# A change to a kernel

A Trainium2 kernel in raw Bass. Each change is traced through the code before it is run; then its result is given, and at the end why.

## The inputs

From the reference program:

~~~python
D_MODEL = 2048
BATCH = 1
SEQ = 512
DEPTH = 1
CHUNK = 64
N_PREV_CHUNKS = 8
BAND = N_PREV_CHUNKS + 1
REL_CLIP = 128
A_HEADS = 8
A_HEAD_DIM = 128
A_WIDTH = A_HEADS * A_HEAD_DIM
LRU_WIDTH = 512
LRU_BLOCKS = 8
LRU_BLOCK_DIM = LRU_WIDTH // LRU_BLOCKS
CONV_WIDTH = 4
LRU_C = 8.0
N_MEM = 256
C_HEADS = 4
C_HEAD_DIM = 128
C_WIDTH = C_HEADS * C_HEAD_DIM
MIX_WIDTH = A_WIDTH + LRU_WIDTH + C_WIDTH
IN_WIDTH = 3 * A_WIDTH + 2 * LRU_WIDTH + C_WIDTH
N_BRANCHES = 3
PEER_HEADS = 8
N_KEYS = 128
N_EXPERTS = N_KEYS * N_KEYS
PEER_QDIM = 256
PEER_HALF = PEER_QDIM // 2
PEER_TOPK = 16
TOK_BLOCK = 128
EPS = 1e-6
NEG = -1e30
kernel_name = "hybrid_chunk_attn_rglru_memxattn_peer"
~~~

The reference program's inputs, by name, type and shape:

~~~text
x: float32 [1, 512, 2048]
mem: float32 [1, 256, 2048]
norm1_g: float32 [2048]
w_in: float32 [2048, 4608]
attn_q_norm_g: float32 [128]
attn_k_norm_g: float32 [128]
rel_bias: float32 [8, 257]
conv_w: float32 [4, 512]
conv_b: float32 [512]
lru_wa: float32 [8, 64, 64]
lru_ba: float32 [512]
lru_wx: float32 [8, 64, 64]
lru_bx: float32 [512]
lru_lambda: float32 [512]
mem_norm_g: float32 [2048]
w_mem_kv: float32 [2048, 1024]
xq_norm_g: float32 [128]
xk_norm_g: float32 [128]
w_gate: float32 [2048, 6144]
b_gate: float32 [6144]
w_branch: float32 [2048, 2048]
w_o: float32 [2048, 2048]
norm2_g: float32 [2048]
w_peer_q: float32 [2048, 2048]
peer_keys: float32 [8, 2, 128, 128]
peer_u: float32 [16384, 2048]
peer_v: float32 [16384, 2048]
~~~

## The kernel

This version passes the check below. Parts that the changes do not touch are left out, as marked.

~~~python
from contextlib import ExitStack
import concourse.bass as bass
import numpy as np
from concourse import mybir
F32 = mybir.dt.float32
U32 = mybir.dt.uint32
F32R = mybir.dt.float32r
ALU = mybir.AluOpType
ACT = mybir.ActivationFunctionType
AX_X = mybir.AxisListType.X
P = 128
D = 2048
KC = D // P
S = 512
TT = S // P
# ... lines 16 to 18 left out
HA = 8
HC = 4
DH = 128
LC = 4
# ... lines 23 to 26 left out
PH = 8
NKEYS = 128
TOPK = 16
JG = 8
NG = NKEYS // JG
ND = S - P
TG = TT - 1
TB = 32
NTB = ND // TB
HT = TB // 4
PAIRS = PH * TOPK
# ... lines 38 to 41 left out
SLOTS = 4
# ... lines 43 to 49 left out
T_WO = T_MIX + 4 * KC
T_PQ = T_WO + KC
S_QK = T_QK - T_LRU
# ... lines 53 to 59 stand in the diff
    def loop(self, turn, per, first=0):
        self.start, self.n, self.turn, self.per = self.start + self.n - first * per, 0, turn, per
# ... lines 62 to 68 left out
    def wait(self, n=None):
        n = self.start + (self.n if n is None else n)
        self.eng.wait_ge(self.sem, n if self.turn is None else self.turn * self.per + n)
def hybrid_block(nc, x_t, mem_t, g1, g2, gmem, head_g, w_memk, w_memv, w_qk, w_lru_in, w_v, rel_rev,
                 lru_w, lru_vec, w_mix, b_gate, w_o, w_pq, keys, w_exp, u_rows, v_rows, out_t):
    ctx = ExitStack()
    with ctx:
        def sb(name, shape, dt=F32):
            return ctx.enter_context(nc.sbuf_tensor(name, shape, dt))
        def sem(name):
            return ctx.enter_context(nc.semaphore(name))
        ones = sb("ones", [P, P])
        ident = sb("ident", [P, P])
        iota = sb("iota", [P, P])
# ... lines 83 to 93 left out
        QM, KV, QC, GL, XL = 0, 4096, 12288, 14336, 16384
        MK, MV, TZ, Z = 18448, 19472, 20496, 22544
        base = -(-nc.sbuf_base // 64) * 64
        def place(name, kib, dims, dt=F32):
            return nc.alloc_sbuf_tensor_at(name, [P, *dims], dt, offset=base + int(kib * 1024))
        xT = place("xT", 0, [KC, S])
        hT = place("hT", 32, [KC, S])
        ring = [place(f"ring{i}", 64 + 8 * i, [16, P]) for i in range(SLOTS)]
# ... lines 102 to 107 left out
        mix_lo = [place("mix_lo_a", 96, [HA, S], F32R), place("mix_lo_b", 152, [LC, S], F32R),
                  place("mix_lo_c", 144, [HC, S], F32R)]
        w_hi = [place(f"w_hi{i}", 80 + 16 * i, [16, P], F32R) for i in range(2)]
        w_lo = [place(f"w_lo{i}", 88 + 16 * i, [16, P], F32R) for i in range(2)]
        h_hi = place("h_hi", 32, [KC, S], F32R)
# ... lines 113 to 127 stand in the diff
        g_act = place("g_act", 202, [PAIRS])
        g_col = [place(f"g_col{i}", 202.5 + i / 16, [1], U32) for i in range(2)]
        ident_r = place("ident_r", 203, [P], F32R)
        def at(offset, *dims):
            n = int(np.prod(dims))
# ... lines 133 to 173 left out
        qp = at(GL, SLOTS, S)
        sc = at(XL, SLOTS, TT, NKEYS)
# ... lines 176 to 185 left out
        route = at(TZ, 3, TT, PH, TOPK)
        gmx = at(MV, TT * PH)
        gsum = at(MV + 32, TT * PH)
        grec = at(MV + 64, TT * PH)
        routeT = at(XL, 3, ND)
        bank = [ctx.enter_context(nc.psum_tensor(f"bank{i}", [P, S], F32)) for i in range(8)]
# ... lines 192 to 197 stand in the diff
        const_made = sem("const_made")
        mem_sq, x_sq = sem("mem_sq"), sem("x_sq")
# ... lines 200 to 234 left out
        h2_ready = sem("h2_ready")
        h2_made, h2_hi = sem("h2_made"), sem("h2_hi")
        raw_in = [sem(f"raw_in{i}") for i in range(2)]
        split_hi, split_lo = sem("split_hi"), sem("split_lo")
        keys_in, pq_copied, pq_scores, sc_copied, sc_free = (
            sem("keys_in"), sem("pq_copied"), sem("pq_scores"), sem("sc_copied"), sem("sc_free"))
        g_shift, g_exp, route_ok, route_tr, route_copied = (
            sem("g_shift"), sem("g_exp"), sem("route_ok"), sem("route_tr"), sem("route_copied"))
        ident_ok, tok_mm, tok_copied = sem("ident_ok"), sem("tok_mm"), sem("tok_copied")
        acc_zero, gath_col, gath_free, gath_gelu, gath_act = (
# ... lines 245 to 256 stand in the diff
        def band_s(e, q):
            return s_sb[e][:, s_at[q]:s_at[q + 1]]
# ... lines 259 to 272 left out
        block = ctx.enter_context(nc.Block())
        @block.sync
        def _(sync):
            def load(tile, src):
                if tile >= SLOTS:
                    sync.wait_ge(tile_done, tile - SLOTS + 1)
                slot = ring[tile % SLOTS][:, :, :].rearrange("p a b -> p (a b)")
                sync.dma_start(slot, src).then_inc(slot_in[tile % SLOTS], 16)
            def row(w, n):
                return w[bass.ds(n, 1)].rearrange("a p n -> p (a n)")
# ... lines 283 to 308 left out
            sync.wait_ge(tile_done, T_WO - 1)
# ... lines 310 to 312 left out
            def load_raw(m, src):
                sync.wait_ge(split_lo, m - 1)
                sync.dma_start(ring[m_slot][:, :, :].rearrange("p a b -> p (a b)"), src).then_inc(raw_in[m_slot], 16)
# ... lines 316 to 349 stand in the diff
                sync.dma_start(out_t[:, 4 * b:4 * b + 4, ND:], xT[:, 4 * b:4 * b + 4, ND:]).then_inc(out_done, 16)
            sync.wait_ge(out_done, 16 * 8)
        @block.gpsimd
        def _(pool):
            nc.gpsimd.memset(ident[:, :], 0.0).then_inc(pool_step, 1)
# ... lines 355 to 361 left out
            def low_part(slot, number):
                for q in range(4):
                    part = slice(4 * q, 4 * q + 4)
# ... lines 365 to 396 left out
            def add_square(c):
# ... lines 398 to 400 left out
                nc.gpsimd.tensor_tensor(sqx, xk, xk, ALU.mult).then_inc(x2_sq, 1)
                pool.wait_ge(x2_sq, c + 1)
                nc.gpsimd.tensor_tensor(sumsq, sumsq, sqx, ALU.add).then_inc(x2_sum, 1)
            with pool.Fori(0, KC // 2 - 1) as t:
                for k in range(2):
                    low_part(1 - k, 2 * t + S_WO + 1 + k)
                    add_square(2 * t + k)
# ... lines 408 to 414 stand in the diff
                                            ALU.subtract).then_inc(split_lo, 1)
            def gather(number, rows, t):
                for b in range(2):
                    pool.wait_ge(gath_free, 2 * t + b + 1 + number * PAIRS)
                    nc.gpsimd.tensor_copy(g_col[b][:, :], g_idx[:, bass.ds(2 * t + b, 1)]).then_inc(gath_col, 1)
                    pool.wait_ge(gath_col, 2 * t + b + 1 + number * PAIRS)
# ... lines 421 to 445 stand in the diff
        @block.scalar
        def _(act_e):
            def f(out, in_, func=ACT.Copy, **kw):
                return nc.scalar.activation(out, in_, func, **kw)
            for dst, src in ((vecs[:, 0:KC], g1), (vecs[:, KC:2 * KC], g2), (vecs[:, 2 * KC:], gmem),
                             (hgain[:, :], head_g), (bgate[:, :], b_gate), (lvec[:, :, :], lru_vec)):
                act_e.dma_start(dst, src).then_inc(vec_in, 16)
# ... lines 453 to 611 left out
            def high(n, b, free):
                act_e.wait_ge(raw_in[b], 16 * (n // 2) + 16)
                if free:
                    act_e.wait_ge(tile_done, n + T_PQ - 1)
                f(w_hi[b][:, :, :], ring[b][:, :, :]).then_inc(split_hi, 1)
            act_e.wait_ge(tile_done, T_PQ)
            high(0, 0, False)
            act_e.wait_ge(norm_ss, 3)
            f(rt2, bank[6][:, :], ACT.Sqrt, scale=1.0 / D, bias=eps[:, 0:1]).then_inc(norm_rt, 1)
            for c in range(KC):
                act_e.wait_ge(h2_made, c + 1)
                f(h_hi[:, c, :], h2[c % 2]).then_inc(h2_hi, 1)
# ... lines 624 to 694 stand in the diff
            st = Steps(dve, dve_step)
# ... lines 696 to 904 left out
            with dve.Fori(0, PH // 2) as t:
                st.loop(t, 2 * (15 * TT + 12))
                for e in range(2):
# ... lines 908 to 929 left out
                    for which, src in ((0, ires), (1, jres), (2, fv)):
                        dst = route[:, which, :, bass.ds(2 * t + e, 1), :].rearrange("p m a k -> p m (a k)")
# ... lines 932 to 934 left out
            gv = route[:, 2, :, :, :].rearrange("p m h k -> p (m h) k")
            step(v.reduce_max(gmx, gv, AX_X))
            v.tensor_tensor(gv, gv, gmx.unsqueeze(2).to_broadcast([P, TT * PH, TOPK]), ALU.subtract).then_inc(g_shift, 1)
            dve.wait_ge(g_exp, 1)
            step(v.reduce_sum(gsum, gv, AX_X))
            step(v.reciprocal(grec, gsum))
            v.tensor_tensor(gv, gv, grec.unsqueeze(2).to_broadcast([P, TT * PH, TOPK]), ALU.mult).then_inc(route_ok, 1)
# ... lines 942 to 1023 stand in the diff
                                bank[b][:, :].rearrange("p (a n) -> p a n", a=4), ALU.add).then_inc(tail_added, 1)
        @block.tensor
        def _(pe):
            def mm(out, lhsT, rhs, start=True, stop=True):
                return nc.tensor.matmul(out, lhsT, rhs, start=start, stop=stop)
# ... lines 1029 to 1069 left out
            def split_mm(out, wh, wl, rh, rl, start, stop):
                mm(out, wh, rh, start=start, stop=False)
                mm(out, wh, rl, start=False, stop=False)
                return mm(out, wl, rh, start=False, stop=stop)
# ... lines 1074 to 1172 left out
            with pe.Fori(0, KC) as c:
# ... lines 1174 to 1178 left out
                first = (0, HA, HA + LC, KC)
# ... lines 1180 to 1193 left out
            mm(bank[6][:, :], ones[:, :], sumsq).then_inc(norm_ss, 1)
            pe.wait_ge(keys_in, 16)
            def scores(n, k):
                pe.wait_ge(pq_copied, n + 1)
                for m in range(TT):
# ... lines 1199 to 1281 stand in the diff
                if c % 4 == 3:
                    ins.then_inc(tail_tr, 1)
def stationary(w):
    k, n = w.shape
    return np.ascontiguousarray(w.reshape(k // P, P, n // P, P).transpose(2, 1, 0, 3)).reshape(n // P, P, -1)
# ... lines 1287 to 1292 left out
def layout(a):
# ... lines 1294 to 1303 left out
    return {
# ... lines 1305 to 1308 left out
        "w_qk": np.concatenate([stationary(w_in[:, :2 * qkv]), stationary(w_in[:, xq0:])]),
        "w_lru_in": stationary(w_in[:, lru0:xq0]), "w_v": moving(w_in[:, 2 * qkv:lru0]),
        "rel_rev": np.ascontiguousarray(a["rel_bias"][:, ::-1]), "lru_w": np.ascontiguousarray(lru_w),
        "lru_vec": np.ascontiguousarray(lru_vec.reshape(8, LC, P).transpose(2, 0, 1)),
# ... lines 1313 to 1319 stand in the diff
    import concourse.bacc as bacc
    from concourse.bass_utils import run_bass_kernel_spmd
    nc = bacc.Bacc("TRN2", target_bir_lowering=False, num_devices=1)
    arrays = {n: np.ascontiguousarray(v) for n, v in layout({n: np.asarray(v) for n, v in inputs.items()}).items()}
# ... lines 1324 to 1329 left out
~~~

## The check

Each version is built for the chip and then run in the instruction-level simulator with its race detector on. The run must end, and the outputs must be finite and agree with the reference within bounds. A version can fail by a data race, a semaphore race, a deadlock, NaN or inf, wrong values, a read of memory that it has not written, or a refusal by the build. The simulator fills memory that was never written with NaN and refuses most reads of bytes that still belong to an earlier tile.

## Change 1, to the kernel above

~~~diff
--- before.py
+++ after.py
@@ -53,7 +53,15 @@
 S_V = T_V - T_LRU
 S_MIX = T_MIX - T_LRU
 S_WO = T_WO - T_LRU
-T_EXP = T_PQ + 2 * PH
+LAG = 4
+R_U1 = 3 * PH
+R_TAB = R_U1 + JG
+R_V = R_TAB + 2 * JG
+TOK_AFTER, ROUTE_AFTER = 4, 6
+BANK_U = (2, 3)
+R_TAIL = R_V + 2 * JG * (NG - LAG)
+R_END = R_TAIL + JG * LAG
+E_R = 2 * PH
 class Steps:
     def __init__(self, eng, sem):
         self.eng, self.sem, self.start, self.n, self.turn, self.per = eng, sem, 0, 0, None, 0
@@ -113,15 +121,16 @@
         h_lo = place("h_lo", 112, [KC, S], F32R)
         h_tok = place("h_tok", 32, [KC, S])[:, :, ND:]
         g_acc = place("g_acc", 112, [KC, S])[:, :, ND:]
-        wt = [place(f"wt{i}", 80 + 16 * i, [NKEYS, TB]) for i in range(2)]
-        ohA = [place(f"ohA{i}", 165 + 4 * i, [HT, P]) for i in range(2)]
-        ohB = [place(f"ohB{i}", (156, 173, 177)[i], [HT, P]) for i in range(3)]
-        gel_first = place("gel_first", 144, [JG, ND])
-        act_hi = place("act_hi", 144, [JG, ND], F32R)
-        act_lo = place("act_lo", 156, [JG, ND], F32R)
-        wg = place("wg", 168, [NTB, JG, TB])
-        gel = [place(f"gel{i}", 180 + 1.5 * i, [ND]) for i in range(2)]
-        grow = [place(f"grow{i}", 183 + 8 * i, [D]) for i in range(2)]
+        ohA = [place("ohA", 112, [KC, S])[:, HT * i:HT * i + HT, ND:] for i in range(2)]
+        ohB = [place(f"ohB{i}", 180.5 + 4 * i, [HT, P]) for i in range(4)]
+        wt = [place(f"wt{i}", (144, 164.5)[i], [NKEYS, TB]) for i in range(2)]
+        act_hi = [place("act_hi", 144, [JG, ND], F32R)[:, :, :], place("act_hi2", 32, [KC, S], F32R)[:, 0:JG, 0:ND]]
+        act_lo = [place("act_lo", 156, [JG, ND], F32R)[:, :, :], place("act_lo2", 32, [KC, S], F32R)[:, JG:, 0:ND]]
+        act_in = [place("act_in", 156, [JG, ND])[:, :, :], place("act_in2", 32, [KC, S])[:, JG:, 0:ND]]
+        wg = [place("wg", 168, [NTB, JG * TB])[:, :, :], place("wg2", 112, [KC, S])[:, 0:NTB, 0:JG * TB]]
+        grow = [place(f"grow{i}", 180 + 8 * i, [D]) for i in range(2)]
+        gel = [place(f"gel{i}", 196.5 + 1.5 * i, [ND]) for i in range(2)]
+        rst = [place(f"rst{i}", 199.5 + 0.375 * i, [3, TB]) for i in range(2)]
         g_idx = place("g_idx", 200.5, [PAIRS], U32)
         g_w = place("g_w", 201, [PAIRS])
         g_dot = place("g_dot", 201.5, [PAIRS])
@@ -192,6 +201,7 @@
         t_ps = [bank[4][:, :], bank[5][:, 0:3 * P], bank[6][:, 0:2 * P], bank[5][:, 3 * P:]]
         rel_dram = nc.dram_tensor("rel_ext", [P, HA, EXT], F32)
         table_dram = nc.dram_tensor("tables", [NTB, P, NKEYS * TB], F32).ap()
+        gel_dram = nc.dram_tensor("gelus", [NKEYS, P, ND], F32).ap()
         slot_in = [sem(f"slot_in{i}") for i in range(SLOTS)]
         tile_done = sem("tile_done")
         mem_in, x_in, vec_in = [sem(f"mem_in{i}") for i in range(4)], [sem(f"x_in{i}") for i in range(4)], sem("vec_in")
@@ -245,12 +255,12 @@
             sem("acc_zero"), sem("gath_col"), sem("gath_free"), sem("gath_gelu"), sem("gath_act"))
         gath_in = [sem(f"gath_in{i}") for i in range(2)]
         tail_tr, tail_added = sem("tail_tr"), sem("tail_added")
-        first_weighed, first_hi = sem("first_weighed"), sem("first_hi")
-        oh_a, oh_j, oh_b = sem("oh_a"), sem("oh_j"), sem("oh_b")
+        oh_i, oh_a, oh_b = sem("oh_i"), sem("oh_a"), sem("oh_b")
         tab_mm, tab_copied = sem("tab_mm"), sem("tab_copied")
         tab_out = [sem(f"tab_out{i}") for i in range(2)]
-        wg_in, u_gelu, act_part, act_ok, y_added = (
-            sem("wg_in"), sem("u_gelu"), sem("act_part"), sem("act_ok"), sem("y_added"))
+        gel_out = [sem(f"gel_out{i}") for i in range(2)]
+        wg_in, act_raw = [sem(f"wg_in{i}") for i in range(2)], [sem(f"act_raw{i}") for i in range(2)]
+        u_gelu, act_part, act_ok, y_added = sem("u_gelu"), sem("act_part"), sem("act_ok"), sem("y_added")
         out_done = sem("out_done")
         wait_held, pool_held = sem("wait_held"), sem("pool_held")
         dve_step, pool_step = sem("dve_step"), sem("pool_step")
@@ -316,34 +326,104 @@
             for m_slot in range(2):
                 sync.wait_ge(quarter_lo, 4 * (S_WO + KC - 1 + m_slot))
                 sync.dma_start(ring[m_slot][:, :, :].rearrange("p a b -> p (a b)"), w_pq[m_slot]).then_inc(raw_in[m_slot], 16)
-            with sync.Fori(1, PH) as t:
-                for m_slot in range(2):
-                    load_raw(2 * t + m_slot, row(w_pq, 2 * t + m_slot))
-            for q in range(JG + 2):
-                m_slot = q % 2
-                load_raw(2 * PH + q, w_exp[q])
-            with sync.Fori(0, NTB // 2) as t:
+            def load_tile(n, src, slot):
+                sync.wait_ge(split_lo, n - 1)
+                sync.dma_start(ring[slot][:, :, :].rearrange("p a b -> p (a b)"), src).then_inc(raw_in[slot], 16)
+            def load_expert(n, slot):
+                load_tile(n, row(w_exp, n - E_R), slot)
+            def store_gelu(e, b):
+                sync.wait_ge(u_gelu, e + 1)
+                sync.dma_start(gel_dram[bass.ds(e, 1)].rearrange("a p n -> p (a n)"), gel[b][:, :]).then_inc(gel_out[b], 16)
+            def query_loads(t, first, last):
+                for k in range(6):
+                    if k == 0 and not first:
+                        store_gelu(2 * t - 1, 1)
+                    if k == 3:
+                        store_gelu(2 * t, 0)
+                    n, slot = 6 * t + k + 3, (k + 3) % 2
+                    if k < 2:
+                        load_tile(n, row(w_pq, 4 * t + k + 2), slot)
+                    elif k == 2:
+                        load_tile(n, row(w_exp, 2 * t + 1), slot)
+                    elif last:
+                        load_expert(n, slot)
+                    elif k < 5:
+                        load_tile(n, row(w_pq, 4 * t + k + 1), slot)
+                    else:
+                        load_tile(n, row(w_exp, 2 * t + 2), slot)
+            load_tile(2, w_exp[0], 0)
+            query_loads(0, True, False)
+            with sync.Fori(1, PH // 2 - 1) as t:
+                query_loads(t, False, False)
+            query_loads(PH // 2 - 1, False, True)
+            def store_and_load(n, b):
+                store_gelu(n - E_R - 1, (b + 1) % 2)
+                load_expert(n + 3, (b + 1) % 2)
+            with sync.Fori(0, JG // 2) as t:
                 for b in range(2):
-                    sync.wait_ge(tab_copied, 16 * t + 8 * b + 8)
-                    sync.dma_start(table_dram[bass.ds(2 * t + b, 1)].rearrange("a p n -> p (a n)"),
-                                   wt[b][:, :, :].rearrange("p a b -> p (a b)")).then_inc(tab_out[b], 16)
-            def load_tables(g):
-                sync.dma_start(wg[:, :, :, :].rearrange("p a b c -> p a (b c)"),
-                               table_dram[:, :, bass.ds(JG * TB * g, JG * TB)].rearrange("t p n -> p t n")
-                               ).then_inc(wg_in, 16)
-            for q in range(JG + 2, 16):
-                m_slot = q % 2
-                load_raw(2 * PH + q, w_exp[q])
+                    store_and_load(2 * t + b + R_U1, b)
+            def store_table(block, b):
+                sync.wait_ge(tab_copied, 8 * block + 8)
+                sync.dma_start(table_dram[bass.ds(block, 1)].rearrange("a p n -> p (a n)"),
+                               wt[b][:, :, :].rearrange("p a b -> p (a b)")).then_inc(tab_out[b], 16)
+            def table_block(t, b, first):
+                n = 2 * t + b + R_TAB
+                store_gelu(n - E_R - 1, (b + 1) % 2)
+                if not first:
+                    store_table(2 * t + b - 1, (b + 1) % 2)
+                load_expert(n + 3, (b + 1) % 2)
+            table_block(0, 0, True)
+            table_block(0, 1, False)
+            with sync.Fori(1, NTB // 2) as t:
+                for b in range(2):
+                    table_block(t, b, False)
+            def load_weights(g, a):
+                sync.dma_start(wg[a], table_dram[:, :, bass.ds(JG * TB * g, JG * TB)].rearrange("t p n -> p t n")
+                               ).then_inc(wg_in[a], 16)
+            def load_gelus(g, a):
+                for b in range(2):
+                    sync.wait_ge(gel_out[b], 64 * g + 64)
+                sync.dma_start(act_in[a], gel_dram[bass.ds(JG * g, JG)].rearrange("j p n -> p j n")).then_inc(act_raw[a], 16)
+            n = R_TAB + NTB
+            store_gelu(n - E_R - 1, 1)
+            store_table(NTB - 1, 1)
+            load_expert(n + 3, 1)
             for b in range(2):
                 sync.wait_ge(tab_out[b], 16 * (NTB // 2))
-            with sync.Fori(1, NG) as g:
-                sync.wait_ge(act_ok, JG * g)
-                load_tables(g)
-                for q in range(16):
-                    m_slot = q % 2
-                    load_raw(16 * g + 2 * PH + q, row(w_exp, 16 * g + q))
+            load_weights(0, 0)
+            load_gelus(0, 0)
+            for n in range(R_TAB + NTB + 1, R_V):
+                store_gelu(n - E_R - 1, (n + 1) % 2)
+                load_expert(n + 3, (n + 1) % 2)
+            with sync.Fori(0, NG - LAG) as g:
+                for q in range(2 * JG):
+                    n = 2 * JG * g + q + R_V
+                    if q == 0:
+                        store_gelu(JG * g + JG * LAG - 1, 1)
+                    if q > JG:
+                        store_gelu(JG * g + JG * LAG + q - JG - 1, (q + 1) % 2)
+                    if q == 2:
+                        sync.wait_ge(act_ok, JG * g + JG)
+                        load_weights(g + 1, 0)
+                    if q == JG:
+                        sync.wait_ge(tile_done, 2 * JG * g + T_PQ + R_V + JG)
+                        load_gelus(g + 1, 0)
+                    load_expert(n + 3, (q + 1) % 2)
+            for k in range(LAG):
+                for q in range(JG):
+                    n = R_TAIL + JG * k + q
+                    if q == 0:
+                        if k == 0:
+                            store_gelu(NKEYS - 1, 1)
+                        if k < LAG - 1:
+                            sync.wait_ge(act_ok, JG * (NG - LAG + k + 1))
+                            sync.wait_ge(tile_done, T_PQ + n)
+                            load_weights(NG - LAG + k + 1, (k + 1) % 2)
+                            load_gelus(NG - LAG + k + 1, (k + 1) % 2)
+                    if n + 3 < R_END:
+                        load_expert(n + 3, (n + 3) % 2)
             for b in range(4):
-                sync.wait_ge(y_added, KC * (NG - 1) + 4 * b + 4)
+                sync.wait_ge(y_added, KC * NG + 4 * b + 4)
                 sync.dma_start(out_t[:, 4 * b:4 * b + 4, 0:ND], xT[:, 4 * b:4 * b + 4, 0:ND]).then_inc(out_done, 16)
             for b in range(4):
                 sync.wait_ge(tail_added, b + 1)
@@ -408,7 +488,7 @@
             low_part(1, S_WO + KC - 1)
             for c in (KC - 2, KC - 1):
                 add_square(c)
-            with pool.Fori(0, PH + JG // 2) as t:
+            with pool.Fori(0, R_V // 2) as t:
                 for b in range(2):
                     pool.wait_ge(split_hi, 2 * t + b + 1)
                     nc.gpsimd.tensor_tensor(w_lo[b][:, :, :], ring[b][:, :, :], w_hi[b][:, :, :].bitcast(F32),
@@ -421,25 +501,7 @@
                     pool.sem_inc(pool_held, 1)
                     pool.indirect_dma_start(grow[b][:, :], None, rows, bass.IndirectOffsetOnAxis(g_col[b][:, :], 0)
                                             ).then_inc(gath_in[b], 16)
-            gather(0, u_rows, 0)
-            def weigh_first(t, b):
-                pool.wait_ge(tab_copied, 8 * t + 8)
-                part = gel_first[:, :, bass.ds(TB * t, TB)]
-                nc.gpsimd.tensor_tensor(part, part, wt[b][:, 0:JG, :], ALU.mult).then_inc(first_weighed, 1)
-            pool.wait_ge(route_copied, 3)
-            pool.wait_ge(u_gelu, JG)
-            with pool.Fori(0, NTB // 6) as u:
-                for i in range(6):
-                    for q in range(4):
-                        rows = ohB[(4 * i + q) % 3][:, :, :]
-                        pool.wait_ge(oh_j, 24 * u + 4 * i + q + 1)
-                        weights = routeT[:, 2, bass.ds(6 * TB * u + TB * i + HT * q, HT)]
-                        nc.gpsimd.tensor_tensor(rows, rows, weights.unsqueeze(2).to_broadcast([P, HT, P]), ALU.mult
-                                                ).then_inc(oh_b, 1)
-                        if i and q == 1:
-                            weigh_first(6 * u + i - 1, (i - 1) % 2)
-                weigh_first(6 * u + 5, 1)
-            with pool.Fori(1, PAIRS // 2) as t:
+            with pool.Fori(0, PAIRS // 2) as t:
                 gather(0, u_rows, t)
             with pool.Fori(0, PAIRS // 2) as t:
                 gather(1, v_rows, t)
@@ -624,71 +686,92 @@
                 if c == 3 * KC // 4 - 1:
                     high(1, 1, False)
             act_e.wait_ge(keys_in, 16)
-            def queries(t):
-                for k in range(4):
-                    act_e.wait_ge(tile_done, 4 * t + T_PQ + k + 1)
-                    act_e.wait_ge(pq_scores, 4 * t)
-                    f(qp[:, k, :], bank[k][:, :]).then_inc(pq_copied, 1)
-                    high_in_turn(t, k)
-                    act_e.wait_ge(pq_scores, 4 * t + k + 1)
-                    act_e.wait_ge(sc_free, 4 * t + k + 1)
-                    f(sc[:, k, :, :], bank[4 + k][:, :].rearrange("p (a b) -> p a b", a=TT)).then_inc(sc_copied, 1)
-            def high_in_turn(t, k):
-                b = k % 2
-                act_e.wait_ge(raw_in[b], 32 * t + 16 * (k // 2 + 1) + 16)
-                act_e.wait_ge(tile_done, 4 * t + T_PQ + k + 1)
+            def high_ahead(n, b):
+                act_e.wait_ge(raw_in[b], n * 8 + (32 - 8 * b))
                 f(w_hi[b][:, :, :], ring[b][:, :, :]).then_inc(split_hi, 1)
-            with act_e.Fori(0, PH // 2) as t:
-                queries(t)
-            act_e.wait_ge(tok_mm, 1)
-            for b in range(4):
-                f(h_tok[:, 4 * b:4 * b + 4, :], bank[b][:, :].rearrange("p (a n) -> p a n", a=4)).then_inc(tok_copied, 1)
-            for q in range(JG):
-                act_e.wait_ge(tile_done, T_EXP + q + 1)
-                f(gel_first[:, q, :], bank[q % 4][:, 0:ND], ACT.Gelu_apprx_tanh).then_inc(u_gelu, 1)
-                if q < JG - 2:
-                    high(2 * PH + q + 2, q % 2, True)
-            act_e.wait_ge(g_shift, 1)
-            gv = route[:, 2, :, :, :].rearrange("p m h k -> p (m h k)")
-            f(gv, gv, ACT.Exp).then_inc(g_exp, 1)
-            for k in range(3):
-                act_e.wait_ge(route_tr, k + 1)
-                f(routeT[:, k, :], bank[4 + k][:, 0:ND]).then_inc(route_copied, 1)
-            with act_e.Fori(0, NTB // 2) as t:
+            def gelu(e, n, b, first=False):
+                act_e.wait_ge(tile_done, n + T_PQ + 1)
+                if not first:
+                    act_e.wait_ge(gel_out[b], 8 * e - 8 * b)
+                f(gel[b][:, :], bank[BANK_U[b]][:, 0:ND], ACT.Gelu_apprx_tanh).then_inc(u_gelu, 1)
+            def query(t, k, n):
+                q = 4 * t + k
+                act_e.wait_ge(tile_done, n + T_PQ + 1)
+                act_e.wait_ge(pq_scores, 4 * t)
+                f(qp[:, k, :], bank[k % 2][:, :]).then_inc(pq_copied, 1)
+            def query_scores(t, k):
+                act_e.wait_ge(pq_scores, 4 * t + k + 1)
+                act_e.wait_ge(sc_free, 4 * t + k + 1)
+                f(sc[:, k, :, :], bank[4 + k][:, :].rearrange("p (a b) -> p a b", a=TT)).then_inc(sc_copied, 1)
+            def two_heads(t, first):
+                for h in range(2):
+                    for side in range(2):
+                        n = 6 * t + 3 * h + side
+                        query(t, 2 * h + side, n)
+                        high_ahead(n, (h + side) % 2)
+                        query_scores(t, 2 * h + side)
+                    n = 6 * t + 3 * h + 2
+                    gelu(2 * t + h, n, h, first)
+                    high_ahead(n, h)
+            two_heads(0, True)
+            with act_e.Fori(1, PH // 2) as t:
+                two_heads(t, False)
+            for j in range(JG):
+                n = R_U1 + j
+                gelu(n - E_R, n, n % 2)
+                high_ahead(n, n % 2)
+                if j == TOK_AFTER:
+                    act_e.wait_ge(tok_mm, 1)
+                    for b in range(4):
+                        f(h_tok[:, 4 * b:4 * b + 4, :], bank[4 + b][:, :].rearrange("p (a n) -> p a n", a=4)).then_inc(tok_copied, 1)
+                if j == ROUTE_AFTER:
+                    act_e.wait_ge(g_shift, 1)
+                    gv = route[:, 2, :, :, :].rearrange("p m h k -> p (m h k)")
+                    f(gv, gv, ACT.Exp).then_inc(g_exp, 1)
+                    for k in range(3):
+                        act_e.wait_ge(route_tr, k + 1)
+                        f(routeT[:, k, :], bank[4 + k][:, 0:ND]).then_inc(route_copied, 1)
+            def table_block(t, b, first):
+                n = 2 * t + b + R_TAB
+                if not first:
+                    gelu(n - E_R - 1, n - 1, (b + 1) % 2)
+                    high_ahead(n - 1, (b + 1) % 2)
+                    act_e.wait_ge(tab_out[b], 16 * t)
+                elif b:
+                    gelu(n - E_R - 1, n - 1, 0)
+                    high_ahead(n - 1, 0)
+                for q in range(8):
+                    act_e.wait_ge(tab_mm, 16 * t + 8 * b + q + 1)
+                    f(wt[b][:, :, 4 * q:4 * q + 4].rearrange("p j t -> p t j"),
+                      bank[4 + q % 4][:, :].rearrange("p (t j) -> p t j", t=4)).then_inc(tab_copied, 1)
+            for b in range(2):
+                table_block(0, b, True)
+            with act_e.Fori(1, NTB // 2) as t:
                 for b in range(2):
-                    act_e.wait_ge(tab_out[b], 16 * t)
-                    if b:
-                        act_e.wait_ge(first_weighed, 2 * t)
-                    for q in range(8):
-                        act_e.wait_ge(tab_mm, 16 * t + 8 * b + q + 1)
-                        f(wt[b][:, :, 4 * q:4 * q + 4].rearrange("p j t -> p t j"),
-                          bank[q][:, :].rearrange("p (t j) -> p t j", t=4)).then_inc(tab_copied, 1)
-                act_e.wait_ge(first_weighed, 2 * t + 1)
-            act_e.wait_ge(tab_out[0], 16 * (NTB // 2))
-            act_e.wait_ge(first_weighed, NTB - 1)
-            high(2 * PH + JG, 0, True)
-            act_e.wait_ge(first_weighed, NTB)
-            for j in range(JG):
-                f(act_lo[:, j, :], gel_first[:, j, :]).then_inc(first_hi, 1)
-            act_e.wait_ge(tab_out[1], 16 * (NTB // 2))
-            high(2 * PH + JG + 1, 1, True)
-            def experts(g, last, steps=range(16)):
-                for q in steps:
-                    act_e.wait_ge(tile_done, 16 * g + T_EXP + q + 1)
+                    table_block(t, b, False)
+            for n in range(R_TAB + NTB - 1, R_V):
+                gelu(n - E_R, n, n % 2)
+                high_ahead(n, n % 2)
+            def expert_pair(g):
+                for q in range(2 * JG):
+                    n = 2 * JG * g + q + R_V
                     if q < JG:
-                        act_e.wait_ge(act_ok, JG * g + max(q - 1, 0))
+                        act_e.wait_ge(tile_done, n + T_PQ + 1)
+                    else:
+                        e = JG * g + JG * LAG + q - JG
+                        act_e.wait_ge(tile_done, n + T_PQ + 1)
+                        act_e.wait_ge(gel_out[q % 2], 8 * e - 8 * (q % 2))
                         f(gel[q % 2][:, :], bank[q % 4][:, 0:ND], ACT.Gelu_apprx_tanh).then_inc(u_gelu, 1)
-                    if not (last and q >= 14):
-                        act_e.wait_ge(raw_in[q % 2], 128 * g + 16 * (PH + q // 2 + 1) + 16)
-                        f(w_hi[q % 2][:, :, :], ring[q % 2][:, :, :]).then_inc(split_hi, 1)
-            experts(0, False, range(JG, 16))
-            with act_e.Fori(1, NG // 2) as g:
-                experts(g, False)
+                    high_ahead(n, q % 2)
+            with act_e.Fori(0, NG // 2) as g:
+                expert_pair(g)
             act_e.wait_ge(gath_free, 2 + PAIRS)
             f(g_act[:, :], g_dot[:, :], ACT.Gelu_apprx_tanh).then_inc(gath_gelu, 1)
-            with act_e.Fori(NG // 2, NG - 1) as g:
-                experts(g, False)
-            experts(NG - 1, True)
+            with act_e.Fori(NG // 2, NG - LAG) as g:
+                expert_pair(g)
+            for n in range(R_TAIL, R_END - 2):
+                act_e.wait_ge(tile_done, n + T_PQ + 1)
+                high_ahead(n, n % 2)
         @block.vector
         def _(dve):
             v = nc.vector
@@ -942,82 +1025,108 @@
             gi, gj, gw = (route[:, w, TG, :, :].rearrange("p h k -> p (h k)") for w in range(3))
             step(v.scalar_tensor_tensor(out=g_idx[:, :], in0=gi, scalar=float(NKEYS), in1=gj, op0=ALU.mult, op1=ALU.add))
             step(v.tensor_copy(g_w[:, :], gw))
-            dve.wait_ge(route_tr, 3)
+            dve.wait_ge(tok_mm, 1)
+            dve.wait_ge(route_copied, 3)
+            def one_hots(t, b, first):
+                v.tensor_copy(rst[b][:, :, :], routeT[:, :, bass.ds(2 * TB * t + TB * b, TB)]).then_inc(oh_i, 1)
+                for q in range(4):
+                    k = 8 * t + 4 * b + q
+                    if not (first and b == 0 and q < 2):
+                        dve.wait_ge(tab_mm, 2 * k - 2)
+                    if q == 0:
+                        dve.wait_ge(oh_i, 2 * t + b + 1)
+                    v.tensor_tensor(ohA[q % 2], iota[:, :].unsqueeze(1).to_broadcast([P, HT, P]),
+                                    rst[b][:, 0, HT * q:HT * q + HT].unsqueeze(2).to_broadcast([P, HT, P]),
+                                    ALU.is_equal).then_inc(oh_a, 1)
+                    for i in range(HT):
+                        c = HT * q + i
+                        v.tensor_scalar(ohB[q][:, i, :], iota[:, :], rst[b][:, 1, c:c + 1], rst[b][:, 2, c:c + 1],
+                                        ALU.is_equal, ALU.mult).then_inc(oh_b, 1)
+            for b in range(2):
+                one_hots(0, b, True)
+            with dve.Fori(1, NTB // 2) as t:
+                for b in range(2):
+                    one_hots(t, b, False)
+            dve.wait_ge(tab_mm, 8 * NTB)
             dve.sem_inc(gath_free, 2)
-            dve.wait_ge(tok_mm, 1)
             v.memset(g_acc, 0.0).then_inc(acc_zero, 1)
-            dve.wait_ge(route_copied, 3)
-            def one_hots(t, first):
-                for k in range(12):
-                    token = 3 * TB * t + HT * k
-                    for which, made, rows, free in ((1, oh_j, ohB[k % 3], 3), (0, oh_a, ohA[k % 2], 2)):
-                        if not first or k >= free:
-                            dve.wait_ge(tab_mm, 24 * t + 2 * (k - free) + 2)
-                        v.tensor_tensor(rows[:, :, :], iota[:, :].unsqueeze(1).to_broadcast([P, HT, P]),
-                                        routeT[:, which, bass.ds(token, HT)].unsqueeze(2).to_broadcast([P, HT, P]),
-                                        ALU.is_equal).then_inc(made, 1)
-            one_hots(0, True)
-            with dve.Fori(1, NTB // 3) as t:
-                one_hots(t, False)
+            dve.sem_inc(y_added, KC)
             def low(b, number):
                 dve.wait_ge(split_hi, number)
                 v.tensor_tensor(w_lo[b][:, :, :], ring[b][:, :, :], w_hi[b][:, :, :].bitcast(F32), ALU.subtract
                                 ).then_inc(split_lo, 1)
-            low(0, 2 * PH + JG + 1)
+            def weigh(g, a, j):
+                raw = act_in[a][:, j, :]
+                v.tensor_tensor(raw.rearrange("p (a b) -> p a b", a=NTB), raw.rearrange("p (a b) -> p a b", a=NTB),
+                                wg[a][:, :, TB * j:TB * j + TB], ALU.mult).then_inc(act_part, 1)
+                dve.wait_ge(act_part, 2 * JG * g + 2 * j + 1)
+                v.tensor_copy(act_hi[a][:, j, :], raw).then_inc(act_part, 1)
+                dve.wait_ge(act_part, 2 * JG * g + 2 * j + 2)
+                v.tensor_tensor(act_lo[a][:, j, :], raw, act_hi[a][:, j, :].bitcast(F32), ALU.subtract).then_inc(act_ok, 1)
+            dve.wait_ge(wg_in[0], 16)
+            dve.wait_ge(act_raw[0], 16)
             for j in range(JG):
-                dve.wait_ge(first_hi, j + 1)
-                v.tensor_tensor(act_hi[:, j, :], gel_first[:, j, :], act_lo[:, j, :].bitcast(F32), ALU.subtract
-                                ).then_inc(act_ok, 1)
-            low(1, 2 * PH + JG + 2)
+                weigh(0, 0, j)
+            dve.wait_ge(split_lo, R_V)
+            for b in range(2):
+                low(b, R_V + b + 1)
             dve.wait_ge(tok_copied, 4)
             def dot(g, q):
                 dve.wait_ge(gath_in[q % 2], 128 * g + 16 * (q // 2) + 16)
                 row = grow[q % 2][:, :].rearrange("p (a n) -> p a n", a=KC)
                 v.scalar_tensor_tensor(out=row, in0=row, scalar=1.0, in1=h_tok, op0=ALU.mult, op1=ALU.mult,
                                        accum_out=g_dot[:, bass.ds(16 * g + q, 1)]).then_inc(gath_free, 1)
-            def gather_add(g, q):
-                dve.wait_ge(gath_in[q % 2], 128 * g + 16 * (q // 2) + 16)
-                dve.wait_ge(gath_free, 16 * g + q + 2)
-                row = grow[q % 2][:, :].rearrange("p (a n) -> p a n", a=KC)
-                v.scalar_tensor_tensor(out=g_acc, in0=row, scalar=g_act[:, bass.ds(16 * g + q - PAIRS, 1)], in1=g_acc,
+            def gather_add(i, b):
+                dve.wait_ge(gath_in[b], 8 * i + (16 - 8 * b) + 8 * PAIRS)
+                dve.wait_ge(gath_free, i + PAIRS + 2)
+                row = grow[b][:, :].rearrange("p (a n) -> p a n", a=KC)
+                v.scalar_tensor_tensor(out=g_acc, in0=row, scalar=g_act[:, bass.ds(i, 1)], in1=g_acc,
                                        op0=ALU.mult, op1=ALU.add).then_inc(gath_free, 1)
-            def weigh(g, q):
-                prod = gel[q % 2][:, :]
-                v.tensor_tensor(prod.rearrange("p (a b) -> p a b", a=NTB), prod.rearrange("p (a b) -> p a b", a=NTB),
-                                wg[:, :, q, :], ALU.mult).then_inc(act_part, 1)
-                dve.wait_ge(act_part, 2 * JG * (g - 1) + 2 * q + 1)
-                v.tensor_copy(act_hi[:, q, :], prod).then_inc(act_part, 1)
-                dve.wait_ge(act_part, 2 * JG * (g - 1) + 2 * q + 2)
-                v.tensor_tensor(act_lo[:, q, :], prod, act_hi[:, q, :].bitcast(F32), ALU.subtract).then_inc(act_ok, 1)
-            def add_outputs(g, q):
-                dve.wait_ge(tile_done, 16 * g + T_EXP + q + 1)
-                for c in (2 * (q - JG), 2 * (q - JG) + 1):
+            def add_outputs(n, q):
+                dve.wait_ge(tile_done, n + T_PQ + 1)
+                for c in (2 * q, 2 * q + 1):
                     v.tensor_tensor(xT[:, c, 0:ND], xT[:, c, 0:ND], bank[4 + c % 4][:, 0:ND], ALU.add).then_inc(y_added, 1)
-            def experts(g, last, gathered):
-                dve.wait_ge(wg_in, 16 * g)
-                for q in range(16):
+            def experts(g, gathered):
+                for q in range(2 * JG):
+                    n = 2 * JG * g + q + R_V
                     if q < JG:
-                        dve.wait_ge(u_gelu, JG * g + q + 1)
-                        weigh(g, q)
-                    else:
-                        add_outputs(g, q)
-                    if not (last and q >= 14):
-                        low(q % 2, 16 * g + q + 2 * PH + 3)
+                        add_outputs(n, q)
+                    low(q % 2, n + 3)
+                    if q == 11:
+                        dve.wait_ge(wg_in[0], 16 * g + 32)
+                        dve.wait_ge(act_raw[0], 16 * g + 32)
+                    if 11 <= q < 15:
+                        weigh(g + 1, 0, 2 * (q - 11))
+                        weigh(g + 1, 0, 2 * (q - 11) + 1)
                     gathered(g, q)
-            for q in range(JG, 16):
-                add_outputs(0, q)
-                low(q % 2, q + 2 * PH + 3)
-                dot(0, 2 * (q - JG))
-                dot(0, 2 * (q - JG) + 1)
-            with dve.Fori(1, NG // 2) as g:
-                experts(g, False, dot)
+            with dve.Fori(0, NG // 2) as g:
+                experts(g, dot)
             dve.wait_ge(gath_gelu, 1)
             v.tensor_tensor(g_act[:, :], g_act[:, :], g_w[:, :], ALU.mult).then_inc(gath_act, 1)
             dve.wait_ge(gath_act, 1)
             dve.wait_ge(acc_zero, 1)
-            with dve.Fori(NG // 2, NG - 1) as g:
-                experts(g, False, gather_add)
-            experts(NG - 1, True, gather_add)
+            def added(g, q):
+                if q < JG:
+                    for i in range(2):
+                        gather_add(24 * g - 12 * NG + 2 * q + i, i)
+                else:
+                    gather_add(24 * g - 12 * NG + JG + q, q % 2)
+            with dve.Fori(NG // 2, NG - LAG) as g:
+                experts(g, added)
+            for k in range(LAG):
+                a = (k + 1) % 2
+                for q in range(JG):
+                    n = R_TAIL + JG * k + q
+                    add_outputs(n, q)
+                    if n + 2 < R_END:
+                        low(q % 2, n + 3)
+                    if k < LAG - 1 and q == 3:
+                        dve.wait_ge(wg_in[a], 16 * (NG - LAG + 1 + (k + 1) // 2) if a == 0 else 16 * (k // 2 + 1))
+                        dve.wait_ge(act_raw[a], 16 * (NG - LAG + 1 + (k + 1) // 2) if a == 0 else 16 * (k // 2 + 1))
+                    if k < LAG - 1 and 3 <= q < 7:
+                        weigh(NG - LAG + k + 1, a, 2 * (q - 3))
+                        weigh(NG - LAG + k + 1, a, 2 * (q - 3) + 1)
+                    gather_add(24 * LAG + JG * k + q, q % 2)
             for b in range(4):
                 dve.wait_ge(tail_tr, b + 1)
                 v.tensor_tensor(xT[:, 4 * b:4 * b + 4, ND:], xT[:, 4 * b:4 * b + 4, ND:],
@@ -1199,83 +1308,116 @@
                     ins = mm(bank[4 + k][:, m * P:(m + 1) * P], qp[:, k, m * P:(m + 1) * P],
                              kys[:, bass.ds(n, 1), :].rearrange("p a n -> p (a n)"))
                 ins.then_inc(pq_scores, 1)
-            def queries(t, first):
-                for k in range(4):
-                    b = k % 2
-                    pe.wait_ge(split_lo, 4 * t + k + 1)
+            def query(t, k, n, b, first):
+                pe.wait_ge(split_lo, n + 1)
+                for c in range(KC):
+                    if first and k == 0:
+                        pe.wait_ge(h2_ready, c + 1)
+                    ins = split_mm(bank[k % 2][:, :], w_hi[b][:, c, :], w_lo[b][:, c, :], h_hi[:, c, :], h_lo[:, c, :],
+                                   c == 0, c == KC - 1)
+                    if c == KC // 2 - 1 and k % 2:
+                        if not first:
+                            pe.wait_ge(sc_copied, 4 * t + k - 4)
+                        scores(4 * t + k - 1, k - 1)
+                ins.then_inc(tile_done, 1)
+            def u_quarter(b, out, part):
+                for c in range(4 * part, 4 * part + 4):
+                    ins = split_mm(out, w_hi[b][:, c, :], w_lo[b][:, c, :], h_hi[:, c, 0:ND], h_lo[:, c, 0:ND],
+                                   c == 0, c == KC - 1)
+                return ins
+            def u_tile(e, n, b, out, first=False, between=None):
+                pe.wait_ge(split_lo, n + 1)
+                if not first:
+                    pe.wait_ge(u_gelu, e - 1)
+                for part in range(4):
+                    ins = u_quarter(b, out, part)
+                    if part == 1 and between is not None:
+                        between()
+                ins.then_inc(tile_done, 1)
+            def last_scores(t, k, first):
+                if not first:
+                    pe.wait_ge(sc_copied, 4 * t + k - 3)
+                scores(4 * t + k, k)
+            def two_heads(t, first):
+                for h in range(2):
+                    for side in range(2):
+                        query(t, 2 * h + side, 6 * t + 3 * h + side, (h + side) % 2, first)
+                    u_tile(2 * t + h, 6 * t + 3 * h + 2, h, bank[BANK_U[h]][:, 0:ND], first,
+                           lambda: last_scores(t, 2 * h + 1, first))
+            two_heads(0, True)
+            with pe.Fori(1, PH // 2) as t:
+                two_heads(t, False)
+            for j in range(JG):
+                n = R_U1 + j
+                u_tile(n - E_R, n, n % 2, bank[BANK_U[n % 2]][:, 0:ND])
+                if j == TOK_AFTER:
+                    pe.wait_ge(ident_ok, 1)
+                    pe.wait_ge(sc_copied, 2 * PH)
                     for c in range(KC):
-                        pe.wait_ge(h2_ready, c + 1)
-                        ins = split_mm(bank[k][:, :], w_hi[b][:, c, :], w_lo[b][:, c, :], h_hi[:, c, :], h_lo[:, c, :],
-                                       c == 0, c == KC - 1)
-                        if c == KC // 2 - 1 and not (first and k == 0):
-                            if not first:
-                                pe.wait_ge(sc_copied, 4 * t + k - 4)
-                            scores(4 * t + k - 1, (k - 1) % 4)
-                    ins.then_inc(tile_done, 1)
-            queries(0, True)
-            with pe.Fori(1, PH // 2) as t:
-                queries(t, False)
-            scores(2 * PH - 1, 3)
-            pe.wait_ge(ident_ok, 1)
-            pe.wait_ge(pq_copied, 2 * PH)
-            for c in range(KC):
-                dst = bank[c // 4][:, (c % 4) * P:(c % 4 + 1) * P]
-                mm(dst, h_hi[:, c, ND:], ident_r[:, :], start=True, stop=False)
-                ins = mm(dst, h_lo[:, c, ND:], ident_r[:, :], start=False, stop=True)
-            ins.then_inc(tok_mm, 1)
-            def u_products(g):
-                for j in range(JG):
-                    b = j % 2
-                    pe.wait_ge(split_lo, 16 * g + 2 * PH + j + 1)
-                    pe.wait_ge(u_gelu, JG * g + max(j - 3, 0))
-                    for c in range(KC):
-                        ins = split_mm(bank[j % 4][:, 0:ND], w_hi[b][:, c, :], w_lo[b][:, c, :],
-                                       h_hi[:, c, 0:ND], h_lo[:, c, 0:ND], c == 0, c == KC - 1)
-                    ins.then_inc(tile_done, 1)
-            pe.wait_ge(tok_copied, 4)
-            u_products(0)
-            pe.wait_ge(route_ok, 1)
-            pe.wait_ge(sc_copied, 2 * PH)
-            for w in range(3):
-                for m in range(TG):
-                    ins = nc.tensor.transpose(bank[4 + w][:, m * P:(m + 1) * P],
-                                              route[:, w, m, :, :].rearrange("p h k -> p (h k)"), ident[:, :])
-                ins.then_inc(route_tr, 1)
+                        dst = bank[4 + c // 4][:, (c % 4) * P:(c % 4 + 1) * P]
+                        mm(dst, h_hi[:, c, ND:], ident_r[:, :], start=True, stop=False)
+                        ins = mm(dst, h_lo[:, c, ND:], ident_r[:, :], start=False, stop=True)
+                    ins.then_inc(tok_mm, 1)
+                if j == ROUTE_AFTER:
+                    pe.wait_ge(route_ok, 1)
+                    pe.wait_ge(tok_copied, 4)
+                    for w in range(3):
+                        for m in range(TG):
+                            ins = nc.tensor.transpose(bank[4 + w][:, m * P:(m + 1) * P],
+                                                      route[:, w, m, :, :].rearrange("p h k -> p (h k)"), ident[:, :])
+                        ins.then_inc(route_tr, 1)
             pe.wait_ge(route_copied, 3)
-            pe.wait_ge(u_gelu, JG)
-            def tables(t, first):
-                for k in range(12):
-                    pe.wait_ge(oh_a, 12 * t + k + 1)
-                    pe.wait_ge(oh_b, 12 * t + k + 1)
-                    for b in (2 * k, 2 * k + 1):
-                        if not first or b >= 8:
-                            pe.wait_ge(tab_copied, 24 * t + b - 7)
-                        for n in range(4):
-                            row = 4 * (b % 2) + n
-                            ins = mm(bank[b % 8][:, n * P:(n + 1) * P], ohA[k % 2][:, row, :], ohB[k % 3][:, row, :])
+            def tables(t, b, first):
+                n = 2 * t + b + R_TAB
+                for q in range(4):
+                    k = 8 * t + 4 * b + q
+                    pe.wait_ge(oh_a, k + 1)
+                    pe.wait_ge(oh_b, HT * k + HT)
+                    for half in range(2):
+                        if not (first and b == 0 and q < 2):
+                            pe.wait_ge(tab_copied, 2 * k + half - 3)
+                        for i in range(4):
+                            at_row = 4 * half + i
+                            ins = mm(bank[4 + 2 * (q % 2) + half][:, i * P:(i + 1) * P], ohA[q % 2][:, at_row, :],
+                                     ohB[q][:, at_row, :])
                         ins.then_inc(tab_mm, 1)
-            tables(0, True)
-            with pe.Fori(1, NTB // 3) as t:
-                tables(t, False)
+                    if q == 0:
+                        pe.wait_ge(split_lo, n + 1)
+                        pe.wait_ge(u_gelu, n - E_R - 1)
+                    ins = u_quarter(b, bank[BANK_U[b]][:, 0:ND], q)
+                ins.then_inc(tile_done, 1)
+            for b in range(2):
+                tables(0, b, True)
+            with pe.Fori(1, NTB // 2) as t:
+                for b in range(2):
+                    tables(t, b, False)
+            for n in range(R_TAB + NTB, R_V):
+                u_tile(n - E_R, n, n % 2, bank[BANK_U[n % 2]][:, 0:ND])
             pe.wait_ge(tab_copied, 8 * NTB)
-            def v_products(g, a_hi, a_lo):
+            def v_products(g, a, n0):
                 for c in range(KC):
                     b = (c // 2) % 2
                     if c % 2 == 0:
-                        pe.wait_ge(split_lo, 16 * g + 2 * PH + JG + c // 2 + 1)
-                    pe.wait_ge(y_added, KC * g + max(c - 3, 0))
+                        pe.wait_ge(split_lo, n0 + c // 2 + 1)
+                    pe.wait_ge(y_added, KC * g + c + KC - 3)
                     for j in range(JG):
                         if c == 0:
                             pe.wait_ge(act_ok, JG * g + j + 1)
                         part = JG * (c % 2) + j
                         ins = split_mm(bank[4 + c % 4][:, 0:ND], w_hi[b][:, part, :], w_lo[b][:, part, :],
-                                       a_hi[:, j, :], a_lo[:, j, :], j == 0, j == JG - 1)
+                                       act_hi[a][:, j, :], act_lo[a][:, j, :], j == 0, j == JG - 1)
                     if c % 2:
                         ins.then_inc(tile_done, 1)
-            v_products(0, act_lo, act_hi)
-            with pe.Fori(1, NG) as g:
-                u_products(g)
-                v_products(g, act_hi, act_lo)
+            with pe.Fori(0, NG - LAG) as g:
+                v_products(g, 0, 2 * JG * g + R_V)
+                for j in range(JG):
+                    pe.wait_ge(split_lo, 2 * JG * g + R_V + JG + j + 1)
+                    pe.wait_ge(u_gelu, JG * g + JG * LAG + j - 3)
+                    for part in range(4):
+                        ins = u_quarter(j % 2, bank[j % 4][:, 0:ND], part)
+                    ins.then_inc(tile_done, 1)
+            for k in range(LAG):
+                v_products(NG - LAG + k, k % 2, R_TAIL + JG * k)
             pe.wait_ge(gath_free, 2 + 2 * PAIRS)
             for c in range(KC):
                 ins = nc.tensor.transpose(bank[c // 4][:, (c % 4) * P:(c % 4 + 1) * P], g_acc[:, c, :], ident[:, :])
@@ -1313,7 +1455,8 @@
         "w_mix": mix.reshape(4 * KC, P, 2048), "b_gate": by_partition(a["b_gate"]),
         "w_o": stationary(a["w_o"]), "w_pq": stationary(a["w_peer_q"]),
         "keys": np.ascontiguousarray(a["peer_keys"].reshape(2 * PH, NKEYS, P).transpose(2, 0, 1)),
-        "w_exp": np.concatenate([u, v], axis=1).reshape(16 * NG, P, 2048),
+        "w_exp": np.concatenate([u[:LAG].reshape(-1, P, 2048), np.stack([v[:-LAG], u[LAG:]], axis=1).reshape(-1, P, 2048),
+                                 v[-LAG:].reshape(-1, P, 2048)]),
         "u_rows": a["peer_u"], "v_rows": a["peer_v"],
     }
 def kernel(**inputs):
~~~

### Trace

1. Hunks in order.
- Constants: LAG=4, R_U1=24, R_TAB=32, R_V=48, R_TAIL=240, R_END=272, E_R=16.
- Placement: ohA moves into columns 384: of the 112 KiB area. ohB becomes four 4 KiB tiles from 180.5. wt moves to 144 and 164.5, grow to 180 and 188, gel to 196.5 and 198, rst to 199.5. Second act/wg copies lie in the h_hi/h_lo areas.
- New DRAM `gelus`. New semaphores oh_i, gel_out[2], wg_in[2], act_raw[2].
- Sync: interleaved query and expert loads, gelu stores, table stores, weight and gelu reloads.
- Pool: 24 turns of two splits, then all gathers; one-hot weighting removed.
- Scalar: queries, gelus, table copies, splits two tiles ahead.
- Vector: fused one-hots, weigh one group ahead, outputs, gathers.
- Tensor: U tiles among queries and tables, V lagging U by four groups.
- Host: w_exp reordered.

2. Tile order. Head pair t has q, q, U, q, q, U at n = 6t..6t+5. Sync's k=0..5 loads n=6t+3..6t+8. For t=0 these are pq 2, pq 3, exp 1, pq 4, pq 5, exp 2, which match. At t=3, k=3..5 loads n=24..26, exp 8..10. Main group g has V at 48+16g..+7 and U group g+4 at +8..+15. The host stacks `v[:-LAG], u[LAG:]` in that order, and 16+256=272=R_END.

3. Splits. `high_ahead(n, b)` waits `n * 8 + (32 - 8 * b)`. n=0 gives 32, the second load of slot 0 (tile 2). n=45, b=1 gives 384, the 24th load (tile 47). Scalar calls it for n=0..31, 32..42 in the table blocks, 43..47, 48..239 and 240..269, so the last tile is 271. Pool splits numbers 1..48; vector takes 49 on, after `dve.wait_ge(split_lo, R_V)`. Each w_hi overwrite follows tile_done of tile n. These counts close.

4. Can the query phase deadlock? Score k=0 is issued inside query tile 1, whose split is already made. Score k=1 is issued inside U tile 2, whose split scalar issues in `high_ahead(0, 0)` before `query_scores(0)`. Bank 0 is reused by k=2 after `scores` waited pq_copied 1, and bank 1 by k=3 after pq_copied 2. No cycle appears.

5. Gelu buffers. e=2 waits gel_out[0] >= 16; e=3 waits gel_out[1] >= 16; each is the previous store of that buffer. Group 0 reload waits 64 on both, four stores each. Whether left-out top-k scratch reaches 196.5 KiB cannot be told from the printed lines.

6. Table phase. The first one-hot write waits tok_mm, so h_lo's tail columns have been read. For k=2, ohA waits tab_mm 2 (k=0 finished). PE's bank 4 rewrite at k=2 waits tab_copied 1 and bank 5 waits 2. oh_b advances 8 per k, and PE waits `HT * k + HT`. `tensor_scalar` with is_equal then mult on two fp32 pointers gives the weighted one-hot. The rst read follows `oh_i`. This part is consistent.

7. Bytes around the tables. wt is NKEYS*TB*4 = 128*32*4 = 16384 bytes, so wt[1] is 164.5..180.5 KiB. grow[0] is 180..188. They share 180..180.5, the end of every wt[1] row. ohB[0] begins exactly at 180.5, but grow does not. What orders the first gather after the last use of wt[1]?

8. The last use is block 11. Scalar writes wt[1], then sync in iteration n=44 runs `store_table(NTB - 1, 1)`, a DMA reading all of wt[1], with completion in tab_out[1] (value 96). Right after it comes `load_expert(n + 3, 1)`, tile 47.

9. The first gather is `gather(0, u_rows, 0)`. It waits `gath_free >= 1`, given by vector's `sem_inc(gath_free, 2)` after `wait_ge(tab_mm, 8 * NTB)`, which covers PE's reads of ohB. Pool is also behind its 48 splits. Split 48 needs scalar's `high_ahead(45, 1)`, issued after all table copies, so scalar's writes of wt[1] are ordered. The store's read remains open.

10. Could split 48 carry the store's completion? It waits raw_in[1] = 384, tile 47's load, issued after the store on the same sync queue. The Trainium skill, DMA: Bandwidth & Descriptors, states that completion is not FIFO per issuing engine, and that only the full semaphore count means a DMA's data landed. A later descriptor finishing does imply that an earlier one on that same SDMA engine and queue has finished reading, so on silicon the danger is narrow; but no wait states the ordering.

11. Other paths to tab_out[1]=96: scalar's `wait_ge(tab_out[b], 16 * t)` ends at 80. Its gelu e=29 waits gel_out[1] of e=27, stored before the table. Sync waits 96 itself, then loads weights, but pool needs none of those loads: tile 47 was issued before that wait. Vector's wg_in wait comes after its gath_free increment. Nothing closes the pair: the gather writes 180..188 while the table store may read 180..180.5.

12. Removed waits. The old scalar code waited tab_out[1] >= 96 before the later split, and old wt lay at 80..112, away from grow. The new layout brings the overlap and has no such wait on the gather's path.

13. Main loop. Reloading wg[0] waits act_ok 8g+8. Reloading act_in[0] over act_lo[0] waits tile_done for all eight V tiles. Vector waits 16g+32 on both. weigh g+1 runs at q=11..14, two each, after V is finished. For U banks at g=0, j=2 waits u_gelu 31, so bank 2 (e=30) is free; j=3 waits 32.

14. y_added starts at 16 and c=4 waits 17, the first addition. g=1, c=0 waits 29, counting bank 4's last use at c=12. The final wait 256+4b+4 matches.

15. Tail. k=0 fills the second copies after tile_done of tile 239, the last U tile, so no U product still reads h_hi/h_lo. wg_in[0] reaches 14*16 for group 14, matching `NG - LAG + 1 + 1`. Second-copy waits are 16 and 32. Gather additions number 4*24+32=128.

16. Weighing. Ring, split, bank and tail protocols hold. One unordered pair is found: the last table store's read of wt[1] against the first gather's write of grow[0], 512 bytes per partition. It does not depend on values, and a detector that goes by waits would report it. The remaining doubt is whether order on the sync queue is credited through tile 47's load. The forecast is a data race.

Verdict before the run: it fails with a data race (chance of passing: 34 in 100).

### Result

The version passed the check.

## Why change 1 passed

A near version failed with a semaphore race:

~~~text
SemaphoreRace: DVE (I-5087) increments semaphore 192:split_lo from 48 to 49 and is not ordered after SP (I-555)'s wait for it >= 48, which can be met by Pool (I-1221) (incremented it to 48) and also by this update: on hardware the wait may pass after either.
~~~

From that version to this one:

~~~diff
--- before.py
+++ after.py
@@ -1068,4 +1068,5 @@
             for j in range(JG):
                 weigh(0, 0, j)
+            dve.wait_ge(split_lo, R_V)
             for b in range(2):
                 low(b, R_V + b + 1)
~~~

The easiest break is the handover of `split_lo` from Pool, which makes splits 1 to 48, to DVE, which makes split 49. For tile 49 SP runs `sync.wait_ge(split_lo, n - 1)`, a wait for 48, then overwrites `ring[1]`, which Pool reads for split 48.

DVE's `low(b, R_V + b + 1)` waits only for `split_hi` 49. Scalar gives that after tile 48 has landed, with no wait on Pool's split 48. The near version had nothing more, and its message names these parties: DVE's increment from 48 to 49, SP's wait for 48, Pool's increment to 48. If DVE's came first, it could supply the count while Pool still read the slot.

`dve.wait_ge(split_lo, R_V)`, with R_V = 48, puts DVE's first increment after Pool's last. The threshold is then already met by Pool alone. The rule comes from the message.

The overlap of `wt[1]` and `grow[0]` is closed too. Pool's split 48 needs `raw_in[1]` at 384, the full count of tile 47's load, issued on SP's queue after the last table store. The Trainium skill, DMA: Bandwidth & Descriptors, says a completed later descriptor on one engine's queue implies the earlier one has finished reading. Both transfers span 128 partitions, so likely all 16 engines.

On a chip. No chip run of this version is shown, and a pass in the simulator leaves that open.

The trace in hindsight. Step 10 went wrong. It wrote that a later descriptor finishing "does imply that an earlier one on that same SDMA engine and queue has finished reading", then dismissed it because "no wait states the ordering". Only the store's read of `wt[1]` had to be over. `store_table(NTB - 1, 1)` precedes `load_expert(n + 3, 1)` on SP, and the wait for 384 takes tile 47's full 16. The warning it cited concerns transfers on different numbers of engines, and writes. Steps 11 ("Nothing closes the pair") and 16 inherit the error; the 512-byte overlap itself is counted correctly.

Step 3 listed "vector takes 49 on, after `dve.wait_ge(split_lo, R_V)`" and closed on counts. It never asked which increments could meet SP's wait for 48, so the riskiest handover passed unexamined. Comparing that wait with `dve.wait_ge(split_hi, number)` would have shown why the extra line is needed.

To carry over. When a counting semaphore passes from one incrementing engine to another, check, for each wait on it that the new engine's first increment could help meet, that this increment is ordered after the wait or after the increments that the wait counted. For a DMA read followed by a reuse of its bytes, check whether a later full-count DMA on the same queue and the same engines already proves the read finished.
